# A change to a kernel

A Trainium2 kernel in raw Bass for eight cores. Each change is traced through the code before it is run; then its result is given, and at the end why.

## The inputs

From the reference program:

~~~python
D_MODEL = 1024
BATCH = 8
SEQ = 2048
DEPTH = 1
CHUNK = 64
N_MEM = 256
HEAD_DIM = 64
D_MIX = D_MODEL
FOX_HEADS = D_MIX // 2 // HEAD_DIM
CHK_HEADS = D_MIX // 2 // HEAD_DIM
D_FOX = FOX_HEADS * HEAD_DIM
D_CHK = CHK_HEADS * HEAD_DIM
LEFT_CHUNKS = 8
BAND = (LEFT_CHUNKS + 1) * CHUNK
MAX_REL = 128
N_REL = 2 * MAX_REL + 1
Q_BLOCK = 128
MEM_HEADS = 4
MEM_HEAD_DIM = D_MODEL // MEM_HEADS
D_FF = 4 * D_MODEL
EPS = 1e-6
D_IN = 3 * D_FOX + FOX_HEADS + 3 * D_CHK
def setup_inputs(seed: int = 0) -> dict:
    key = jax.random.key(seed)
    ks = jax.random.split(key, 24)
    f32 = jnp.float32
    def w(k, shape, fan_in):
        return jax.random.normal(k, shape, f32) * fan_in ** -0.5
    def gain(k, n):
        return 1.0 + 0.05 * jax.random.normal(k, (DEPTH, n), f32)
    return {
        'x': jax.random.normal(ks[0], (BATCH, SEQ, D_MODEL), f32),
        'mem': jax.random.normal(ks[1], (BATCH, N_MEM, D_MODEL), f32),
        'w_in': w(ks[2], (DEPTH, D_MODEL, D_IN), D_MODEL),
        'b_fgt': 3.0 + 0.1 * jax.random.normal(ks[3], (DEPTH, FOX_HEADS), f32),
        'rel_bias': 0.2 * jax.random.normal(ks[4], (DEPTH, CHK_HEADS, N_REL), f32),
        'g_fox_out': gain(ks[5], D_FOX),
        'g_chk_out': gain(ks[6], D_CHK),
        'w_out': w(ks[7], (DEPTH, D_MIX, D_MODEL), D_MIX),
        'g_mix_pre': gain(ks[8], D_MODEL),
        'g_mix_post': gain(ks[9], D_MODEL),
        'g_mem_kv': gain(ks[10], D_MODEL),
        'w_mq': w(ks[11], (DEPTH, D_MODEL, D_MODEL), D_MODEL),
        'w_mk': w(ks[12], (DEPTH, D_MODEL, D_MODEL), D_MODEL),
        'w_mv': w(ks[13], (DEPTH, D_MODEL, D_MODEL), D_MODEL),
        'w_mo': w(ks[14], (DEPTH, D_MODEL, D_MODEL), D_MODEL),
        'g_mem_pre': gain(ks[15], D_MODEL),
        'g_mem_post': gain(ks[16], D_MODEL),
        'w_ff1': w(ks[17], (DEPTH, D_MODEL, D_FF), D_MODEL),
        'w_ff2': w(ks[18], (DEPTH, D_FF, D_MODEL), D_FF),
        'g_ff_pre': gain(ks[19], D_MODEL),
        'g_ff_post': gain(ks[20], D_MODEL),
    }
~~~

## The kernel

This version passes the check below. Parts that the changes do not touch are left out, as marked.

~~~python
import numpy as np
from contextlib import ExitStack
import concourse.bass as bass
import concourse.mybir as mybir
from concourse.bass_utils import run_bass_kernel_spmd
F32 = mybir.dt.float32
BF16 = mybir.dt.bfloat16
AF = mybir.ActivationFunctionType
ALU = mybir.AluOpType
EPS = 1e-6
S_TOK = 2048
D = 1024
NSB = 4
D_IN = 3080
NW = 3
BANKS = {"before": {"L": (0, 1, 2, 3, 4, 5)},
         "first": {"L": (0, 1), "S": (2, 3, 4, 5)},
         "middle": {"L": (0, 1, 2, 3), "S": (4, 5), "F": (0, 1, 2, 3)},
         "last": {"L": (4, 5, 6, 7), "S": (4, 5), "F": (0, 1, 2, 3)}}
GROUPS = [("fq", 0), ("fk", 512), ("fv", 1024), ("cq", 1544), ("ck", 2056), ("cv", 2568)]
def host_consts():
    c = np.zeros((128, 896), np.float32)
# ... lines 23 to 33 left out
def rel_layout(rel):
    p, q = np.arange(128)[:, None], np.arange(128)[None, :]
    idx = np.concatenate([128 - p + q, np.minimum(256 - p + q, 256)], axis=1)
    return np.ascontiguousarray(rel[:, idx].transpose(1, 0, 2))
def attn_items(I, kind):
    if kind == "fox":
        return [(e, j) for j in range(4 * I + 4) for e in range(2)]
    jl = list(range(max(0, 4 * I - 4), 4 * I + 4))
    first = max(4 * I - 1, 0)
    jl.remove(first)
    return [(e, j) for j in [first] + jl for e in range(2)]
def attn_cols(I, kind, j):
    if kind == "fox":
        return max(j - 4 * I, 0) * 128, 512
    lo, hi = max(j, 4 * I), min(j + 4, 4 * I + 3)
    return (lo - 4 * I) * 128, (hi - 4 * I + 1) * 128
def attn_masks(I, kind, j):
    if kind == "fox":
        r = j - 4 * I
        return [(r * 128, 128, "tri", 0)] if r >= 0 else []
    lo, hi = max(j, 4 * I), min(j + 4, 4 * I + 3)
    out = []
    near = [a for a in (j, j + 1) if lo <= a <= hi]
    if near:
        out.append(((near[0] - 4 * I) * 128, 128 * len(near), "E01", (near[0] - j) * 128))
    if lo <= j + 4 <= hi:
        out.append(((j + 4 - 4 * I) * 128, 128, "m4", 0))
    return out
def attention(J):
    flat = []
    for kind in ("fox", "chk"):
        for m in range(4):
            js = [j for e, j in attn_items(J, kind) if e == 0]
            flat += [(kind, m, j, j == js[-1]) for j in js]
    ahead = 2 if J == 0 else 1
    slots, later = [], []
    for i in range(len(flat) + ahead):
        units, hold, extra = [], 0, []
        before = flat[i - ahead] if i >= ahead else None
        cur = flat[i] if i < len(flat) else None
        if before:
            kind, m, j, last = before
            units += [("sb", J, kind, m, e, j) for e in range(2)]
            if last:
                if kind == "chk":
                    units += [u for us in later for u in us]
                    later = []
                units.append(("nm", J, kind, m))
                hold = 2 if J else 1
        if cur:
            units += [("sa", J, cur[0], cur[1], e, cur[2]) for e in range(2)]
        if before and before[3]:
            if kind == "fox":
                extra = [("pj", J, "cq", m)]
                if m == 3:
                    later = [[("sq", J, kind, 0), ("sq", J, kind, 1)], [("sq", J, kind, 2), ("sq", J, kind, 3)],
                             [("gf", J, kind)], [("gd", J, kind, 0), ("gd", J, kind, 1)], [("gd", J, kind, 2), ("gd", J, kind, 3)]]
            else:
                later.append([("sq", J, kind, m)])
        elif later:
            units += later.pop(0)
        slots.append((units, hold, extra))
    later += [[("gf", J, "chk")], [("gd", J, "chk", 0), ("gd", J, "chk", 1)], [("gd", J, "chk", 2), ("gd", J, "chk", 3)]]
    return slots, later
def site_beats(I, site, nxt, fill):
    def op(t, h):
        return ("op", I, site, t, h)
    ob = [("ob", I, site, t) for t in range(4)]
    xa = [("xa", nxt, I, t) for t in range(4)]
    xb = [("xb", nxt, I, t) for t in range(4)]
    tr = [("tr", nxt, I, t) for t in range(4)]
    beats = [[op(0, 0)], [op(0, 1)], [ob[0], op(1, 0)], [xa[0], op(1, 1)], [xb[0], ob[1], op(2, 0)], [tr[0], xa[1], op(2, 1)],
             [xb[1], ob[2], op(3, 0)], [tr[1], xa[2], op(3, 1)]]
    a = [("q" if nxt == "mem" else "f1", I, c, 0) for c in range(3)]
    if fill:
        border = [[xb[2], ob[3], fill[0]], [tr[2], xa[3], fill[1]], [a[0], xb[3], fill[2]], [a[1], tr[3], fill[3]]]
    else:
        border = [[xb[2], ob[3]], [tr[2], xa[3], a[0]], [a[1], xb[3]], [a[2], tr[3]]]
    return [(0.6, b) for b in beats] + [(0.8 if fill else 1.0, b) for b in border]
def front_beats(I):
    J = I + 1
    beats = []
    fill = {name: [("pj", J, name, c) for c in range(4)] if J < NSB else [] for name in ("fv", "ck", "cv")}
    if I < 0:
        first = fill
        fill = {name: [("pj", 1, name, c) for c in range(4)] for name in ("ck", "cv")}
        beats += [(1.0, [("pj", 1, "fk", c)]) for c in range(4)]
        beats += [(0.3, [("fg", 1)])] + [(1.0, [u]) for u in first["ck"]] + [(0.2, [("cs", 1)])]
        beats += [(1.0, [u] + ([("e01",)] if u[3] == 1 else [])) for u in first["cv"]]
        beats += [(1.0, [("pj", 1, "fv", c)]) for c in range(4)]
        beats += [(1.0, [u]) for u in fill["ck"]]
        beats += [(1.0, [("xa", "kv", 0, mt), ("xb", "kv", 0, mt), fill["cv"][mt]]) for mt in range(2)]
        beats += [(1.0, [("tr", "kv", 0, mt), fill["cv"][2 + mt]]) for mt in range(2)]
        beats += [(0.5, [("kk", dc)]) for dc in range(8)]
        return beats
    if I == 0:
        fill = {"ck": [], "cv": [("vv", mt, h) for h in range(2) for mt in range(2)]}
    beats += [(1.0, ([("fo", I - 1, 3)] if c == 0 and I else []) + [u]) for c, u in enumerate(fill["ck"])]
    beats += site_beats(I, "mix", "mem", fill["cv"])
    beats += [(1.0, [("q", I, dc) + ((1,) if dc < (2 if fill["cv"] else 3) else ())]) for dc in range(4)] + [(0.5, [("ms", I, 0)])]
    beats += [(1.0, [("q", I, dc)]) for dc in range(4, 6)] + [(0.5, [("ms", I, 1)])]
    beats += [(1.0, [("q", I, dc)]) for dc in range(6, 8)] + [(0.5, [("ms", I, 2)]), (0.8, [("mp", I, 0)]), (0.5, [("ms", I, 3)])]
    beats += [(0.8, [("mp", I, hd)]) for hd in range(1, 4)]
    return beats + site_beats(I, "mem", "ff", [])
def f1_beats(I):
    beats = []
    for f in range(32):
        units = []
        if I + 2 < NSB and f in (2, 6, 10, 14):
            units += [("xa", "mix", I + 2, f // 4), ("xb", "mix", I + 2, f // 4)]
        if I + 2 < NSB and f in (4, 8, 12, 16):
            units += [("tr", "mix", I + 2, f // 4 - 1)]
        beats.append((1.0, units + [("f1", I, f) + ((1,) if f < 3 else ())]))
    return beats
def f2_beats(I):
    beats = []
    for half in range(2):
        for kg in range(4):
            for t in range(4):
                units = [("f2", I, half, kg, t)]
                if half == 1 and kg == 3 and t:
                    units.append(("fo", I, t - 1))
                beats.append((1.0, units))
    return beats
def merge(slots, beats):
    out, more = [], []
    rate = len(slots) / sum(w for w, _ in beats)
    due, hold, at = 1.0, 0, 0
    for w, units in beats:
        while due >= 1.0 and hold <= 0 and at < len(slots):
            own, hold, extra = slots[at]
            out += own
            more += extra
            hold -= len(extra)
            at += 1
            due -= 1.0
        out += units + more
        more = []
        hold -= 1
        due += rate * w
    for units, _, extra in slots[at:]:
        out += units + extra
    return out
def projections(J):
    fq, fk, fv = [[("pj", J, name, c) for c in range(4)] for name in ("fq", "fk", "fv")]
    if J == 0:
        xab = [[("xa", "mix", 1, t), ("xb", "mix", 1, t)] for t in range(4)]
        tr = [("tr", "mix", 1, t) for t in range(4)]
        return ([("fg", J), fq[0], fq[1], ("cs", J), fq[2], fq[3]] + xab[0] + fk[0:1] + xab[1] + fk[1:2] + tr[0:1] + fk[2:3] + xab[2] + tr[1:2] +
                [("bi", J)] + fk[3:4] + fv[0:1] + xab[3] + tr[2:3] + fv[1:3] + tr[3:4] + fv[3:4])
    if J == 1:
        return [("phase", "middle")] + fq + [("bi", J)]
    return ([("ones",)] if J == 2 else []) + [("fg", J), fq[0], fq[1], ("cs", J), fq[2], fq[3]] + fk[0:2] + [("bi", J)] + fk[2:4] + fv
def schedule():
    seq = []
    for t in range(4):
        seq += [("xa", "mix", 0, t), ("xb", "mix", 0, t), ("tr", "mix", 0, t)]
    later = []
    for J in range(NSB):
        pos = dict(zip((2, 6, 8, 10), later))
        for i, u in enumerate(projections(J)):
            seq += pos.pop(i, []) + [u]
        seq += [u for units in pos.values() for u in units]
        slots, later = attention(J)
        seq += [("phase", "first")] if J == 0 else []
        I = J - 1
# ... lines 200 to 203 left out
    I = NSB - 1
    rest = [(1.0, units) for units in later]
    for w, units in front_beats(I):
        rest.append((0.5 if units[-1][0] == "op" else 1.5 if w == 1.0 and units[-1][0] != "q" else 0.6, units))
    sums = [(units, 0, []) for _, units in f2_beats(I - 1)]
    seq += [("phase", "last")] + [u for units, _, _ in sums[:3] for u in units] + merge(sums[3:], rest) + [("fo", I - 1, 3)]
    for _, units in f1_beats(I) + f2_beats(I):
        seq += units
    return seq + [("fo", I, 3)]
def slab_of(J, name):
    return ("in", 0 if J == 1 and name in ("fk", "fv", "ck", "cv") else J, name)
def tables(seq):
    n, top = {}, {}
# ... lines 217 to 225 left out
    def signal(name, label):
        top[name] = top.get(name, 0) + 1
        n[name, label] = top[name]
        at[name, label] = here
    def sits(label, done, ring="L"):
        b = min([x for x in BANKS[phase][ring] if x not in held], key=lambda x: used[x])
        bank[label], bank_before[label] = b, last_done[b]
        used[b], last_done[b] = len(bank), done
    def holds(kind, size, label, done):
        r = tmps.setdefault(kind, [])
        tmp[label] = len(r) % size
        tmp_before[label] = r[len(r) - size] if len(r) >= size else None
        r.append(done)
    def slab(key, done):
        if key not in slabs:
            slabs.append(key)
        slab_end[key] = done
    for here, u in enumerate(seq):
        k = u[0]
        part = u[3] if k in ("q", "f1") and len(u) == 4 else None
        if part == 0:
            slab(("q", u[1], u[2] // 4) if k == "q" else ("f1", u[1], u[2] // 4), None)
            opened.append(u[0:3])
            if k == "q":
                ev[u[0:3]] = "dv_ev"
                sits(u[0:3], ("dv_ev", u[0:3]))
            else:
                sits(u[0:3], ("ac_rl", u[1:3]))
            held.append(bank[u[0:3]])
            continue
        elif part == 1:
            u = u[0:3]
            held.remove(bank[u])
        if k == "phase":
            phase = u[1]
            if phase == "last":
                last_done[6] = last_done[7] = ("dv_nr", (NSB - 1, "chk", 3))
        elif k == "xa":
            xn_no[u[1:]] = len(xn_no)
            signal("ac_xr", u[1:])
        elif k == "xb":
            signal("dv_xn", u[1:])
        elif k == "tr":
            signal("pe_tr", u[1:])
            signal("dv_tr", u[1:])
            sits(u, ("dv_tr", u[1:]))
        elif k in ("kk", "vv", "pj", "q"):
            signal("pe_pj", u)
            both = k in ("kk", "vv") or (k == "pj" and u[2] in ("fq", "fk", "fv"))
            ev.setdefault(u, "ac_ev" if both and len(ev) % 2 == 0 else "dv_ev")
            signal(ev[u], u)
            if u not in opened:
                sits(u, (ev[u], u), "S" if sums else "L")
            if k != "pj" or u[2] != "cq" or u[1] == 0:
                key = {"kk": ("k", u[1] // 4), "vv": ("v", u[-1]), "pj": slab_of(u[1], u[2]) if k == "pj" else 0, "q": ("q", u[1], u[-1] // 4 if k == "q" else 0)}[k]
                slab(key, ("pe_pj", u))
        elif k == "fg":
            signal("pe_fg", u[1])
            signal("dv_fl", u[1])
            signal("ac_gl", u[1])
            signal("dv_fn", u[1])
            sits(u, ("dv_fl", u[1]))
        elif k == "cs":
            signal("pe_cs", u[1])
            signal("dv_cs", u[1])
            sits(u, ("dv_cs", u[1]))
        elif k == "bi":
            signal("dv_bi", u[1])
        elif k == "sa":
            signal("pe_s", u[1:])
            signal("ac_ex", u[1:])
            if attn_masks(u[1], u[2], u[5]):
                signal("dv_mk", u[1:])
            sits(u, ("ac_ex", u[1:]), "S")
            holds(*(("pt", 4) if u[1] else ("pt first", 8)), u[1:], ("pe_pv", u[1:]))
        elif k == "sb":
            signal("pe_pv", u[1:])
        elif k == "nm":
            signal("ac_nr", u[1:])
            signal("dv_nr", u[1:])
            holds("rd", 1, u, ("dv_nr", u[1:]))
        elif k == "sq":
            signal("ac_sq", u[1:])
        elif k == "gf":
            signal("pe_gf", u[1:])
            signal("ac_gr", u[1:])
            sits(u, ("ac_gr", u[1:]), "S")
            holds("lnv", 1, u, ("dv_gd", u[1:] + (3,)))
        elif k == "gd":
            signal("dv_gd", u[1:])
        elif k == "op":
            signal("pe_op", u[1:])
            signal("ac_ps", u[1:])
            signal("dv_pg", u[1:])
            sits(u, ("dv_pg", u[1:]))
            holds("op", 4, u, ("dv_po", u[1:4]))
            slab(("out" if u[2] == "mix" else "mo", u[1], u[4]), ("pe_op", u[1:]))
            if u[4] == 1:
                signal("dv_pa", u[1:4])
        elif k == "ob":
            signal("ac_pr", u[1:])
            signal("dv_po", u[1:])
        elif k == "ms":
            for mt in range(2):
                signal("pe_ms", u[1:] + (mt,))
                signal("ac_me", u[1:] + (mt,))
                sits(u + (mt,), ("ac_me", u[1:] + (mt,)))
        elif k == "mp":
            signal("pe_mn", u[1:])
            signal("ac_mr", u[1:])
            sits(u, ("ac_mr", u[1:]))
            holds("mrd", 2, u, ("dv_mo", u[1:] + (1,)))
            for c in range(2):
                signal("pe_mv", u[1:] + (c,))
                signal("dv_mo", u[1:] + (c,))
                sits(u + (c,), ("dv_mo", u[1:] + (c,)))
        elif k == "f1":
            signal("pe_f1", u[1:])
            signal("ac_rl", u[1:])
            signal("dv_f1", u[1:])
            if u not in opened:
                sits(u, ("ac_rl", u[1:]))
            holds("ff", 2, u, ("dv_f1", u[1:]))
            slab(("f1", u[1], u[2] // 4), ("pe_f1", u[1:]))
        elif k == "f2":
# ... lines 351 to 356 left out
            if kg == 3:
                signal("ac_fs", (I, half, t))
                signal("dv_fg", (I, half, t))
                if half == 1:
                    holds("ff", 2, ("f2", I, half, t), ("dv_fo", (I, t)))
        elif k == "ones":
            signal("dv_ones", 1)
            signal("dv_ones", 2)
# ... lines 365 to 384 left out
    for J in range(1, NSB):
# ... lines 386 to 389 left out
    return dict(n=n, names=sorted(top), bank=bank, bank_before=bank_before, tmp=tmp, tmp_before=tmp_before, loads=loads,
                slab_at=slab_at, ones_after=ones_after, xn_no=xn_no, ev=ev)
class Once:
    def __init__(self, eng):
        self.eng = eng
        self.seen = {}
    def wait_ge(self, sem, val):
        if self.seen.get(sem.name, 0) < val:
            self.seen[sem.name] = val
            self.eng.wait_ge(sem, val)
def build():
    nc = bass.Bass("TRN2", target_bir_lowering=False)
    SEQ = schedule()
    T = tables(SEQ)
    n, tmp_of, slab_at = T["n"], T["tmp"], T["slab_at"]
    def din(name, shape):
        return nc.dram_tensor(name, shape, F32, kind="ExternalInput").ap()
# ... lines 407 to 429 left out
    out_d = nc.dram_tensor("out", [S_TOK, D], F32, kind="ExternalOutput").ap()
    es = ExitStack()
    def sb(name, shape, dt):
        return es.enter_context(nc.sbuf_tensor(name, shape, dt))
# ... lines 434 to 443 left out
    GC = dict(mix=0, mem=8, ff=16, kv=24, fox=32, chk=36)
# ... lines 445 to 459 left out
    rd = sb("rd", [128, 512], F32)
# ... lines 461 to 471 left out
    bank = [es.enter_context(nc.psum_tensor(f"bank{i}", [128, 512], F32)) for i in range(8)]
    fv_slots = fv[:].rearrange("p a m e d -> p (a m e d)").rearrange("p (k n) -> p k n", n=512)
    def slots_of(I, slot, cnt):
        return (fv_slots if I == NSB - 1 else arena)[:, slot:slot + cnt, :].rearrange("p a b -> p (a b)")
    def mem_pt(I, hd, mt):
        return slots_of(I, 2 * hd + mt, 1)
    def mem_rd(u):
        return slots_of(u[1], 8 + 2 * tmp_of[u], 2).bitcast(F32)
    def op_tmp(u):
        return slots_of(u[1], 12 + 2 * tmp_of[u], 2).bitcast(F32)
    def xnp(site, I, t):
        no = T["xn_no"][site, I, t]
        return slots_of(0 if site == "mix" else I, (16 if no in (2, 3) else 20) + 2 * (no % 2), 2)
    def arena_f32(slot, cnt):
        return arena[:, slot:slot + cnt, :].rearrange("p a b -> p (a b)").bitcast(F32)
# ... lines 487 to 494 left out
    RT = xresf[:, 2048:4096].rearrange("p (h q) -> p h q", h=8)
# ... lines 496 to 504 left out
    s = {k: es.enter_context(nc.semaphore(k)) for k in T["names"]}
    ac_own = es.enter_context(nc.semaphore("ac_own"))
    dv_own = es.enter_context(nc.semaphore("dv_own"))
    d = {k: es.enter_context(nc.semaphore("d_" + k)) for k in
# ... lines 509 to 511 left out
    def bank_of(label):
        return bank[T["bank"][label]]
    def bcast_row(ap1d, cnt):
        return bass.AP(tensor=ap1d.tensor, offset=0, ap=[[0, 128], [1, cnt]])
    def wview(w):
        return w.rearrange("(kc p) n -> p kc n", p=128)
    w_in_v = wview(w_in_d)
    w2_v = wview(w_ff2_d)
    def slab_src(key):
        kind = key[0]
        if kind == "in":
            c0 = dict(GROUPS)[key[2]]
            return w_in_v[:, :, c0:c0 + 512]
        if kind == "f1":
            return wview(w_ff1_d)[:, :, key[2] * 512:(key[2] + 1) * 512]
        if kind == "f2":
            return w2_v[:, key[3] * 8:(key[3] + 1) * 8, key[2] * 512:(key[2] + 1) * 512]
        w = {"k": w_mk_d, "v": w_mv_d, "out": w_out_d, "q": w_mq_d, "mo": w_mo_d}[kind]
        return wview(w)[:, :, key[-1] * 512:(key[-1] + 1) * 512]
    def gain_row(I, site):
        i = ("mix", "mem", "ff").index(site)
        if I < NSB - 1:
            return gbc, d["gbc"], 16 * (3 * I + i + 1)
        return (gbc, d["gbc"], 16 * (3 * I + 1)) if site == "ff" else (gbc_last, d["gbc_last"], 16 * (i + 1))
    def xr(I, t):
        return (xres_last if I == NSB - 1 else xres)[:, t, :]
    def xs_buf(J, t):
        return xfirst[t] if J == 0 or (J == 1 and t >= 2) else xstage[t % 2]
    def xs_ready(J, t):
        if J == 0 or (J == 1 and t >= 2):
            return d[f"xf{t}"], 16 * (J + 1)
        return d[f"xs{t % 2}"], 16 * (1 if J == 1 else 2 * J - 2 + t // 2)
    def slab_buf(key):
        return wsl[slab_at[key][0]]
    def slab_sem(key):
        return d[f"w{slab_at[key][0]}"], 16 * slab_at[key][1]
    def k_ready(I, kind, m):
        name = "fk" if kind == "fox" else "ck"
        return ("pj", I, name, m)
    def gcol_load(eng, k, dram, cnt):
        src = bass.AP(tensor=dram.tensor, offset=0, ap=[[1, 128], [128, cnt]])
        eng.dma_start(out=gcol[:, GC[k]:GC[k] + cnt], in_=src, allow_slow_non_contiguous=True).then_inc(d["g_" + k], 16)
    def pe_program(eng):
        pe = Once(eng)
        def take_bank(label):
            before = T["bank_before"][label]
            if before is not None:
                pe.wait_ge(s[before[0]], n[before])
            return bank_of(label)
        def token_cols(u):
            return (0, 512) if len(u) == 3 else (256 * u[3], 256 * u[3] + 256)
        def mm(out, pairs, first=True, last=True):
            inst = None
            for i, (l, r) in enumerate(pairs):
                inst = eng.matmul(out, lhsT=l, rhs=r, start=(first and i == 0), stop=(last and i == len(pairs) - 1))
            return inst
        def tr(u):
            _, site, I, t = u
            pe.wait_ge(s["dv_xn"], n["dv_xn", u[1:]])
            b = take_bank(u)[:].bitcast(BF16).rearrange("p (c q) -> p c q", c=8)
            xn = xnp(site, I, t)
            inst = None
            for c in range(8):
                inst = eng.transpose(b[:, c, :], xn[:, c * 128:(c + 1) * 128], ident_bf)
            inst.then_inc(s["pe_tr"], 1)
        def kk(u):
            dc = u[1]
            wt = slab_buf(("k", dc // 4))
            pe.wait_ge(*slab_sem(("k", dc // 4)))
            pe.wait_ge(s["dv_tr"], n["dv_tr", ("kv", 0, 1)])
            b = take_bank(u)
            mm(b[:, 0:256], [(wt[:, k, (dc % 4) * 128:(dc % 4) * 128 + 128], memT[:, k, 0:256]) for k in range(8)]).then_inc(s["pe_pj"], 1)
        def vv(u):
            _, mt, h = u
            wt = slab_buf(("v", h))
            pe.wait_ge(*slab_sem(("v", h)))
            b = take_bank(u)
            mm(b[:, :], [(memT[:, k, mt * 128:(mt + 1) * 128], wt[:, k, :]) for k in range(8)]).then_inc(s["pe_pj"], 1)
        def fg(u):
            I = u[1]
            pe.wait_ge(d["wfg"], 16)
            b = take_bank(u)
            inst = None
            for t in range(4):
                pe.wait_ge(s["dv_tr"], n["dv_tr", ("mix", I, t)])
                inst = mm(b[:, t * 8:(t + 1) * 8], [(hT[I][:, k, t * 128:(t + 1) * 128], wfg[:, k, :]) for k in range(8)])
            inst.then_inc(s["pe_fg"], 1)
        def cs(u):
            I = u[1]
            pe.wait_ge(d["cf"], 16)
            pe.wait_ge(s["dv_fn"], n["dv_fn", I])
            b = take_bank(u)
            inst = None
            for t in range(4):
                mm(b[:, 16 * t:16 * t + 8], [(tri_f, fl[:, t, :])])
                inst = mm(b[:, 16 * t + 8:16 * t + 16], [(ones_f, fl[:, t, :])])
            inst.then_inc(s["pe_cs"], 1)
        def pj(u):
            _, I, name, c = u
            if name == "cq" and I:
# ... lines 612 to 623 left out
            inst.then_inc(s["pe_pj"], 1)
        def sa(u):
            _, I, kind, m, e, j = u
            q = ("pj", I, "fq" if kind == "fox" else "cq", m)
# ... lines 628 to 640 left out
        def sb_(u):
# ... lines 642 to 644 left out
            if g not in G_seen:
                G_seen.append(g)
                if len(G_seen) > 1:
                    pe.wait_ge(s["dv_nr"], n["dv_nr", G_seen[-2]])
            if attn_masks(I, kind, j):
                pe.wait_ge(s["dv_mk"], n["dv_mk", u[1:]])
# ... lines 651 to 655 left out
            O = bank[6 + e]
# ... lines 657 to 660 left out
        def gf(u):
            _, I, kind = u
            pe.wait_ge(s["ac_sq"], n["ac_sq", (I, kind, 3)])
            b = take_bank(u)
            off = 0 if kind == "fox" else 4
            mm(b[:, :], [(ones_bf, yT[I][:, off + m, :]) for m in range(4)]).then_inc(s["pe_gf"], 1)
# ... lines 667 to 681 left out
        def q(u):
            _, I, dc = u[0:3]
            c0, c1 = token_cols(u)
            wt = slab_buf(("q", I, dc // 4))
            pe.wait_ge(*slab_sem(("q", I, dc // 4)))
            pe.wait_ge(s["dv_tr"], n["dv_tr", ("mem", I, c1 // 128 - 1)])
            b = take_bank(u[0:3]) if c0 == 0 else bank_of(u[0:3])
            inst = mm(b[:, c0:c1], [(wt[:, k, (dc % 4) * 128:(dc % 4) * 128 + 128], h2T[I][:, k, c0:c1]) for k in range(8)])
            if c1 == 512:
                inst.then_inc(s["pe_pj"], 1)
        def ms(u):
            _, I, hd = u
            for c in range(2):
                for lab in (("q", I, 2 * hd + c), ("kk", 2 * hd + c)):
                    pe.wait_ge(s[T["ev"][lab]], n[T["ev"][lab], lab])
            for mt in range(2):
                b = take_bank(u + (mt,))
                mm(b[:, :], [(kmT[:, 2 * hd + c, mt * 128:(mt + 1) * 128], qT[I][:, 2 * hd + c, :]) for c in range(2)]).then_inc(s["pe_ms"], 1)
        def mp(u):
            _, I, hd = u
            P = [mem_pt(I, hd, mt) for mt in range(2)]
            pe.wait_ge(s["ac_me"], n["ac_me", (I, hd, 1)])
            b = take_bank(u)
            mm(b[:, :], [(ones_bf, P[mt]) for mt in range(2)]).then_inc(s["pe_mn"], 1)
            for lab in [("vv", mt, h) for mt in range(2) for h in range(2)]:
                pe.wait_ge(s[T["ev"][lab]], n[T["ev"][lab], lab])
            for c in range(2):
                b = take_bank(u + (c,))
                col = (2 * hd + c) * 128
                mm(b[:, :], [(vm[:, mt, col:col + 128], P[mt]) for mt in range(2)]).then_inc(s["pe_mv"], 1)
        def f1(u):
            _, I, f = u[0:3]
            c0, c1 = token_cols(u)
            wt = slab_buf(("f1", I, f // 4))
            pe.wait_ge(*slab_sem(("f1", I, f // 4)))
            pe.wait_ge(s["dv_tr"], n["dv_tr", ("ff", I, c1 // 128 - 1)])
            b = take_bank(u[0:3]) if c0 == 0 else bank_of(u[0:3])
            cc = f % 4
            inst = mm(b[:, c0:c1], [(wt[:, k, cc * 128:(cc + 1) * 128], h3T[I][:, k, c0:c1]) for k in range(8)])
            if c1 == 512:
                inst.then_inc(s["pe_f1"], 1)
        def f2(u):
            _, I, half, kg, t = u
            pe.wait_ge(*slab_sem(("f2", I, half, kg)))
            pe.wait_ge(s["dv_f1"], n["dv_f1", (I, kg * 8 + 7)])
            lab = ("f2", I, half, t)
            b = take_bank(lab) if kg == 0 else bank_of(lab)
            wt = slab_buf(("f2", I, half, kg))
            mm(b[:, :], [(arena[:, kg * 8 + i, t * 128:(t + 1) * 128], wt[:, i, :]) for i in range(8)],
               first=(kg == 0), last=(kg == 3)).then_inc(s["pe_f2"], 1)
        pe.wait_ge(d["cbf"], 16)
        parts = dict(tr=tr, kk=kk, vv=vv, fg=fg, cs=cs, pj=pj, sa=sa, sb=sb_, gf=gf, op=op, q=q, ms=ms, mp=mp, f1=f1, f2=f2)
# ... lines 734 to 736 left out
    def act_program(eng):
# ... lines 738 to 740 left out
        def chain(inst):
            inst.then_inc(ac_own, 1)
            own[0] += 1
        def settle():
            act.wait_ge(ac_own, own[0])
        def xa(u):
            _, site, I, t = u
            no = T["xn_no"][u[1:]]
# ... lines 749 to 763 left out
            eng.activation(out=r, in_=l, func=AF.Exp, scale=-0.5).then_inc(s["ac_xr"], 1)
        def e01(u):
            act.wait_ge(s_setup, 1)
            eng.activation(out=E01[:, :, :], in_=RT, func=AF.Exp).then_inc(s_setup_a, 1)
        def evac(u):
            if T["ev"][u] != "ac_ev":
                return
# ... lines 771 to 778 left out
            else:
# ... lines 780 to 784 left out
                elif name in ("fv", "cv"):
                    src = b[:, :].rearrange("p (m e d) -> p m e d", m=4, e=2, d=64)
                    dst = fv[:, 4 * I + c, :, 0:3:2, :] if name == "fv" else cv[:, (4 * I + c) % 8, :, 0:3:2, :]
                    act.wait_ge(s["dv_ones"], n["dv_ones", 2 if name == "fv" and I >= 2 else 1])
                    eng.copy(out=dst, in_=src).then_inc(s["ac_ev"], 1)
                else:
                    dst = fkT[:, c, I * 512:(I + 1) * 512] if name == "fk" else ckT[:, c, (I % 2) * 512:(I % 2) * 512 + 512]
                    eng.copy(out=dst, in_=b[:, :]).then_inc(s["ac_ev"], 1)
        def fg(u):
            I = u[1]
            act.wait_ge(s["dv_fl"], n["dv_fl", I])
            chain(eng.activation(out=fl[:], in_=fl[:], func=AF.Exp, scale=-1.0))
            settle()
            eng.activation(out=fl[:], in_=fl[:], func=AF.Ln, bias=1.0, scale=1.0).then_inc(s["ac_gl"], 1)
        def sa(u):
            _, I, kind, m, e, j = u
            h = 2 * m + e
# ... lines 802 to 810 left out
            eng.activation(out=pt_of(u)[:, n0:n1], in_=bank_of(u)[:, n0:n1], func=AF.Exp, bias=bias,
                           scale=1.0).then_inc(s["ac_ex"], 1)
        def nm(u):
            g = u[1:]
            take_tmp(act, u)
            act.wait_ge(s["pe_pv"], n["pe_pv", g + attn_items(g[0], g[1])[-1]])
            eng.activation(out=rd[0:64, :], in_=bank[6][64:128, :], func=AF.Ln)
            chain(eng.activation(out=rd[64:128, :], in_=bank[7][0:64, :], func=AF.Ln))
            settle()
            eng.activation(out=rd[:, :], in_=rd[:, :], func=AF.Exp, scale=-1.0).then_inc(s["ac_nr"], 1)
        def sq(u):
            g = u[1:]
            I, kind, m = g
            act.wait_ge(s["dv_nr"], n["dv_nr", g])
            act.wait_ge(s["pe_pj"], max(n["pe_pj", ("pj", I, name, 3)] for name in ("ck", "cv", "cq")))
            off = 0 if kind == "fox" else 4
            eng.activation(out=yT[I][:, off + m, :], in_=y32[:, m, :], func=AF.Square).then_inc(s["ac_sq"], 1)
        def gf(u):
            take_tmp(act, u)
            act.wait_ge(s["pe_gf"], n["pe_gf", u[1:]])
            chain(eng.activation(out=lnv[:], in_=bank_of(u)[:, :], func=AF.Ln, bias=EPS, scale=1.0 / 512))
            settle()
            eng.activation(out=lnv[:], in_=lnv[:], func=AF.Exp, scale=-0.5).then_inc(s["ac_gr"], 1)
        def op(u):
            _, I, site, t, h = u
            act.wait_ge(s["pe_op"], n["pe_op", u[1:]])
            junk_free()
            eng.activation(out=junk[:], in_=bank_of(u)[:, :], func=AF.Square, accum_out=post_col(site, t, h)).then_inc(s["ac_ps"], 1)
            junk_by[:] = ["ac_ps", n["ac_ps", u[1:]]]
        junk_by = []
        def junk_free():
            if junk_by:
                act.wait_ge(s[junk_by[0]], junk_by[1])
        def ob(u):
            _, I, site, t = u
            act.wait_ge(s["dv_pa"], n["dv_pa", u[1:]])
            chain(eng.activation(out=post_col(site, t, 3), in_=post_col(site, t, 2), func=AF.Ln, bias=EPS, scale=1.0 / D))
            settle()
            eng.activation(out=post_col(site, t, 4), in_=post_col(site, t, 3), func=AF.Exp, scale=-0.5).then_inc(s["ac_pr"], 1)
        def ms(u):
            _, I, hd = u
            for mt in range(2):
                act.wait_ge(s["pe_ms"], n["pe_ms", u[1:] + (mt,)])
                eng.activation(out=mem_pt(I, hd, mt), in_=bank_of(u + (mt,))[:, :], func=AF.Exp).then_inc(s["ac_me"], 1)
        def mp(u):
            take_tmp(act, u)
            mrd = mem_rd(u)
            act.wait_ge(s["pe_mn"], n["pe_mn", u[1:]])
            chain(eng.activation(out=mrd, in_=bank_of(u)[:, :], func=AF.Ln))
            settle()
            eng.activation(out=mrd, in_=mrd, func=AF.Exp, scale=-1.0).then_inc(s["ac_mr"], 1)
        def f1(u):
            rl = f32p[take_tmp(act, u)]
            act.wait_ge(s["pe_f1"], n["pe_f1", u[1:]])
            eng.activation(out=rl[:], in_=bank_of(u)[:, :], func=AF.Relu).then_inc(s["ac_rl"], 1)
        def f2(u):
            _, I, half, kg, t = u
            if kg < 3:
                return
            act.wait_ge(s["pe_f2"], n["pe_f2", u[1:]])
            junk_free()
            eng.activation(out=junk[:], in_=bank_of(("f2", I, half, t))[:, :], func=AF.Square,
                           accum_out=post_col("ff", t, half)).then_inc(s["ac_fs"], 1)
            junk_by[:] = ["ac_fs", n["ac_fs", (I, half, t)]]
        def fo(u):
            _, I, t = u
            act.wait_ge(s["dv_fa"], n["dv_fa", u[1:]])
            chain(eng.activation(out=post_col("ff", t, 3), in_=post_col("ff", t, 2), func=AF.Ln, bias=EPS, scale=1.0 / D))
            settle()
            eng.activation(out=post_col("ff", t, 4), in_=post_col("ff", t, 3), func=AF.Exp, scale=-0.5).then_inc(s["ac_fr"], 1)
# ... lines 881 to 884 left out
        parts = dict(xa=xa, e01=e01, kk=evac, vv=evac, pj=evac, q=evac, fg=fg, sa=sa, nm=nm, sq=sq, gf=gf, op=op, ob=ob, ms=ms, mp=mp,
                     f1=f1, f2=f2, fo=fo)
# ... lines 887 to 889 left out
    def begun(u):
        return u[0] in ("q", "f1") and len(u) == 4 and u[3] == 0
    def whole(u):
        return u[0:3] if u[0] in ("q", "f1") else u
    def post_col(site, t, i):
        c = 24 + 20 * ("mix", "mem", "ff").index(site) + 5 * t + i
        return stat[:, c:c + 1]
    def xn_col(no, i):
        c = 3 * (no % 8) + i
        return stat[:, c:c + 1]
    def pt_of(u):
        return (ptile if u[1] else pt_first)[tmp_of[u[1:]]]
    def norm_src(site, I, t):
        if site == "mix":
            return xs_buf(I, t)
        return xres[:, t, :] if site == "kv" else xr(I, t)
    def take_tmp(eng, label):
        before = T["tmp_before"][label]
        if before is not None:
            eng.wait_ge(s[before[0]], n[before])
        return tmp_of[label]
    def dve_program(eng):
        dve = Once(eng)
        own = [0]
        def chain(inst):
            inst.then_inc(dv_own, 1)
            own[0] += 1
        def settle():
            dve.wait_ge(dv_own, own[0])
        def xb(u):
            _, site, I, t = u
            no = T["xn_no"][u[1:]]
            dve.wait_ge(s["ac_xr"], n["ac_xr", u[1:]])
            eng.tensor_scalar(out=xnp(site, I, t), in0=norm_src(site, I, t), scalar1=xn_col(no, 2), scalar2=None,
                              op0=ALU.mult).then_inc(s["dv_xn"], 1)
        def tr(u):
            _, site, I, t = u
            g0 = GC[site]
            gb = gcol[:, g0:g0 + 8].unsqueeze(2).to_broadcast([128, 8, 128])
            dst = memT if site == "kv" else dstT[site][I]
            dve.wait_ge(d["g_" + site], 16)
            dve.wait_ge(s["pe_tr"], n["pe_tr", u[1:]])
            b = bank_of(u)[:].bitcast(BF16).rearrange("p (c q) -> p c q", c=8)
            eng.tensor_tensor(out=dst[:, :, t * 128:(t + 1) * 128], in0=b, in1=gb, op=ALU.mult).then_inc(s["dv_tr"], 1)
        def e01(u):
            dve.wait_ge(d["cch"], 16)
            dve.wait_ge(d["RT"], 16)
            eng.tensor_tensor(out=RT, in0=RT, in1=cch[:, :].unsqueeze(2).to_broadcast([128, 8, 256]), op=ALU.subtract).then_inc(s_setup, 1)
            dve.wait_ge(d["cbf"], 16)
            dve.wait_ge(s_setup_a, 1)
            eng.tensor_tensor(out=E01[:, :, 0:128], in0=E01[:, :, 0:128], in1=m0_bf.unsqueeze(1).to_broadcast([128, 8, 128]),
                              op=ALU.mult).then_inc(s_setup, 1)
        def ones(u):
            end = T["ones_after"]
            dve.wait_ge(s[end[0]], n[end])
            eng.memset(fv[:, 8:16, :, 1, :], 1.0).then_inc(s["dv_ones"], 1)
        def evac(u):
            if T["ev"][u] != "dv_ev":
                return
# ... lines 949 to 956 left out
            else:
                _, I, name, c = u
                if name in ("fq", "cq"):
                    dve.wait_ge(s_zero, 1)
                    eng.tensor_scalar(out=qz[0:64, 2 * c, :], in0=b[0:64, :], scalar1=0.125, scalar2=None, op0=ALU.mult)
                    eng.tensor_scalar(out=qz[64:128, 2 * c + 1, :], in0=b[64:128, :], scalar1=0.125, scalar2=None,
                                      op0=ALU.mult).then_inc(s["dv_ev"], 1)
                elif name in ("fv", "cv"):
                    src = b[:, :].rearrange("p (m e d) -> p m e d", m=4, e=2, d=64)
                    dst = fv[:, 4 * I + c, :, 0:3:2, :] if name == "fv" else cv[:, (4 * I + c) % 8, :, 0:3:2, :]
                    dve.wait_ge(s["dv_ones"], n["dv_ones", 2 if name == "fv" and I >= 2 else 1])
                    eng.tensor_copy(out=dst, in_=src).then_inc(s["dv_ev"], 1)
                else:
                    dst = fkT[:, c, I * 512:(I + 1) * 512] if name == "fk" else ckT[:, c, (I % 2) * 512:(I % 2) * 512 + 512]
                    eng.tensor_copy(out=dst, in_=b[:, :]).then_inc(s["dv_ev"], 1)
        def fg(u):
            I = u[1]
            dve.wait_ge(d["bf"], 16)
            dve.wait_ge(s["pe_fg"], n["pe_fg", I])
            if I:
                dve.wait_ge(s["pe_cs"], n["pe_cs", I - 1])
            eng.tensor_tensor(out=fl[:], in0=bank_of(u)[:, 0:32].rearrange("p (t h) -> p t h", t=4),
                              in1=bfbc[:, :].unsqueeze(1).to_broadcast([128, 4, 8]), op=ALU.add).then_inc(s["dv_fl"], 1)
            dve.wait_ge(s["ac_gl"], n["ac_gl", I])
            eng.tensor_scalar(out=fl[:], in0=fl[:], scalar1=-1.0, scalar2=None, op0=ALU.mult).then_inc(s["dv_fn"], 1)
        def cs(u):
            I = u[1]
# ... lines 984 to 986 left out
            for t in range(4):
                TT = 4 * I + t
                o = 16 * t
                inst = eng.tensor_tensor(out=c_all[:, TT, :], in0=b[:, o:o + 8], in1=carry[:, TT, :], op=ALU.add)
                chain(eng.tensor_tensor(out=carry[:, TT + 1, :], in0=b[:, o + 8:o + 16], in1=carry[:, TT, :], op=ALU.add)) if t < 3 else \
                    eng.tensor_tensor(out=carry[:, TT + 1, :], in0=b[:, o + 8:o + 16], in1=carry[:, TT, :], op=ALU.add).then_inc(s["dv_cs"], 1)
                if t < 3:
                    settle()
        def bi(u):
            I = u[1]
            nj = 4 * I + 4
            dve.wait_ge(s["dv_cs"], n["dv_cs", I])
            if I:
                dve.wait_ge(s["ac_ex"], n["ac_ex", (I - 1, "fox", 3) + attn_items(I - 1, "fox")[-1]])
            eng.tensor_tensor(out=biasI[:, 0:nj, :], in0=carry[:, nj - 2, :].unsqueeze(1).to_broadcast([128, nj, 8]),
                              in1=c_all[:, 0:nj, :], op=ALU.subtract).then_inc(s["dv_bi"], 1)
        def sa(u):
            _, I, kind, m, e, j = u
            masks = attn_masks(I, kind, j)
            if not masks:
                return
            P = pt_of(u)
            dve.wait_ge(d["cbf"], 16)
            if kind == "chk":
                dve.wait_ge(s_setup, 2)
            dve.wait_ge(s["ac_ex"], n["ac_ex", u[1:]])
            inst = None
            for c0, w, which, mc in masks:
                mk = E01[:, 2 * m + e, mc:mc + w] if which == "E01" else mask_bf[which]
                inst = eng.tensor_tensor(out=P[:, c0:c0 + w], in0=P[:, c0:c0 + w], in1=mk, op=ALU.mult)
            inst.then_inc(s["dv_mk"], 1)
        def nm(u):
            g = u[1:]
            I, kind, m = g
            if kind == "chk":
                dve.wait_ge(s["dv_gd"], n["dv_gd", (I, "fox", m)])
            elif I:
                dve.wait_ge(s["dv_gd"], n["dv_gd", (I - 1, "chk", m)])
            dve.wait_ge(s["ac_nr"], n["ac_nr", g])
            eng.tensor_tensor(out=y32[0:64, m, :], in0=bank[6][0:64, :], in1=rd[0:64, :], op=ALU.mult)
            eng.tensor_tensor(out=y32[64:128, m, :], in0=bank[7][64:128, :], in1=rd[64:128, :], op=ALU.mult).then_inc(s["dv_nr"], 1)
        def gd(u):
            _, I, kind, m = u
            g0, off = GC[kind], 0 if kind == "fox" else 4
            dve.wait_ge(d["g_" + kind], 16)
            dve.wait_ge(s["ac_gr"], n["ac_gr", (I, kind)])
            dve.wait_ge(s["dv_nr"], n["dv_nr", (I, kind, m)])
            eng.scalar_tensor_tensor(out=yT[I][:, off + m, :], in0=y32[:, m, :], scalar=gcol[:, g0 + m:g0 + m + 1],
                                     in1=lnv[:], op0=ALU.mult, op1=ALU.mult).then_inc(s["dv_gd"], 1)
        def op(u):
            _, I, site, t, h = u
            row, loaded, cnt = gain_row(I, site)
            dve.wait_ge(loaded, cnt)
            take_tmp(dve, u)
            tmp = op_tmp(u)
            dve.wait_ge(s["ac_ps"], n["ac_ps", u[1:]])
            eng.tensor_tensor(out=tmp, in0=bank_of(u)[:, :], in1=row[:, h * 512:(h + 1) * 512], op=ALU.mult).then_inc(s["dv_pg"], 1)
            if h == 1:
                eng.tensor_tensor(out=post_col(site, t, 2), in0=post_col(site, t, 0), in1=post_col(site, t, 1),
                                  op=ALU.add).then_inc(s["dv_pa"], 1)
        def ob(u):
            _, I, site, t = u
            if site == "mix":
                dve.wait_ge(d[f"xr{t}"], 16 * (I + 1))
            dve.wait_ge(s["dv_pg"], n["dv_pg", u[1:] + (1,)])
            dve.wait_ge(s["ac_pr"], n["ac_pr", u[1:]])
            inst = None
            for h in range(2):
                xs = xr(I, t)[:, h * 512:(h + 1) * 512]
                inst = eng.scalar_tensor_tensor(out=xs, in0=op_tmp(("op", I, site, t, h)), scalar=post_col(site, t, 4), in1=xs,
                                                op0=ALU.mult, op1=ALU.add)
            inst.then_inc(s["dv_po"], 1)
        def mp(u):
            _, I, hd = u
            mrd = mem_rd(u)
            dve.wait_ge(s["ac_mr"], n["ac_mr", u[1:]])
            for c in range(2):
                dve.wait_ge(s["pe_mv"], n["pe_mv", u[1:] + (c,)])
                eng.tensor_tensor(out=oT[I][:, 2 * hd + c, :], in0=bank_of(u + (c,))[:, :], in1=mrd, op=ALU.mult).then_inc(s["dv_mo"], 1)
        def f1(u):
            _, I, f = u
            rl = f32p[tmp_of[u]]
            dve.wait_ge(s["ac_rl"], n["ac_rl", u[1:]])
            eng.tensor_tensor(out=arena[:, f, :], in0=rl[:], in1=rl[:], op=ALU.mult).then_inc(s["dv_f1"], 1)
        def f2(u):
            _, I, half, kg, t = u
            if kg < 3:
                return
            dst = half0[I][:, t, :] if half == 0 else f32p[take_tmp(dve, ("f2", I, half, t))][:]
            row, loaded, cnt = gain_row(I, "ff")
            dve.wait_ge(loaded, cnt)
            dve.wait_ge(s["ac_fs"], n["ac_fs", (I, half, t)])
            eng.tensor_tensor(out=dst, in0=bank_of(("f2", I, half, t))[:, :], in1=row[:, half * 512:(half + 1) * 512],
                              op=ALU.mult).then_inc(s["dv_fg"], 1)
        def fo(u):
            _, I, t = u
            eng.tensor_tensor(out=post_col("ff", t, 2), in0=post_col("ff", t, 0), in1=post_col("ff", t, 1), op=ALU.add).then_inc(s["dv_fa"], 1)
            dve.wait_ge(s["dv_fg"], n["dv_fg", (I, 1, t)])
            dve.wait_ge(s["ac_fr"], n["ac_fr", (I, t)])
            inst = None
            for h in range(2):
                src = half0[I][:, t, :] if h == 0 else f32p[tmp_of[("f2", I, 1, t)]][:]
                xs = xr(I, t)[:, h * 512:(h + 1) * 512]
                inst = eng.scalar_tensor_tensor(out=xs, in0=src, scalar=post_col("ff", t, 4), in1=xs, op0=ALU.mult, op1=ALU.add)
            inst.then_inc(s["dv_fo"], 1)
        eng.memset(fv[:, 0:8, :, 1, :], 1.0)
        eng.memset(cv[:, :, :, 1, :], 1.0).then_inc(s["dv_ones"], 1)
        eng.memset(qz[0:64, 1:8:2, :].bitcast(F32), 0.0)
        eng.memset(qz[64:128, 0:8:2, :].bitcast(F32), 0.0).then_inc(s_zero, 1)
        chain(eng.memset(carry[:, 0, :], 0.0))
        parts = dict(ones=ones, xb=xb, tr=tr, e01=e01, kk=evac, vv=evac, pj=evac, q=evac, fg=fg, cs=cs, bi=bi, sa=sa, nm=nm, gd=gd, op=op, ob=ob, mp=mp,
                     f1=f1, f2=f2, fo=fo)
        for u in SEQ:
            if u[0] in parts and not begun(u):
                parts[u[0]](whole(u))
    def pool_program(eng):
        pool = Once(eng)
        eng.dma_start(out=wfg[:], in_=w_in_v[:, :, 1536:1544]).then_inc(d["wfg"], 16)
        for key, end in T["loads"]:
            if end is not None:
                pool.wait_ge(s[end[0]], n[end])
            if key[0] == "cq":
                eng.dma_start(out=wcq[:], in_=w_in_v[:, :, 1544 + key[2] * 128:1544 + key[2] * 128 + 128]).then_inc(d["wcq"], 16)
            else:
                eng.dma_start(out=slab_buf(key), in_=slab_src(key)).then_inc(slab_sem(key)[0], 16)
    def sp_program(eng):
        sp = Once(eng)
        def load_xs(J, t):
            if J == 1 and t >= 2:
                sp.wait_ge(s["dv_xn"], n["dv_xn", ("mix", 0, t)])
            elif J == 2 and t < 2:
                sp.wait_ge(s["dv_xn"], n["dv_xn", ("mix", 1, t)])
            elif J >= 2:
                sp.wait_ge(s["dv_xn"], n["dv_xn", ("mix", J - 1, t + 2) if t < 2 else ("mix", J, t - 2)])
            rows = slice((4 * J + t) * 128, (4 * J + t + 1) * 128)
            eng.dma_start(out=xs_buf(J, t), in_=x_d[rows, :]).then_inc(xs_ready(J, t)[0], 16)
        def load_xr(I, t):
            eng.dma_start(out=xr(I, t), in_=x_d[(4 * I + t) * 128:(4 * I + t + 1) * 128, :]).then_inc(d[f"xr{t}"], 16)
        def load_gbc(k, dram):
            eng.dma_start(out=gbc[:], in_=bcast_row(dram, D)).then_inc(d["gbc"], 16)
# ... lines 1127 to 1183 left out
    s_setup = es.enter_context(nc.semaphore("dv_setup"))
    s_setup_a = es.enter_context(nc.semaphore("ac_setup"))
    s_zero = es.enter_context(nc.semaphore("dv_zero"))
# ... lines 1187 to 1194 left out
_NC_CACHE = {}
def kernel(**inputs):
# ... lines 1197 to 1199 left out
    B = x.shape[0]
# ... lines 1201 to 1221 left out
~~~

## The check

Each version is built for the chip and then run in the instruction-level simulator with its race detector on. The run must end, and the outputs must be finite and agree with the reference within bounds. A version can fail by a data race, a semaphore race, a deadlock, NaN or inf, wrong values, a read of memory that it has not written, or a refusal by the build. The simulator fills memory that was never written with NaN and refuses most reads of bytes that still belong to an earlier tile.

## Change 1, to the kernel above

~~~diff
--- before.py
+++ after.py
@@ -79,12 +79,13 @@
                     units += [u for us in later for u in us]
                     later = []
                 units.append(("nm", J, kind, m))
+                extra = [("ny", J, kind, m)]
                 hold = 2 if J else 1
         if cur:
             units += [("sa", J, cur[0], cur[1], e, cur[2]) for e in range(2)]
         if before and before[3]:
             if kind == "fox":
-                extra = [("pj", J, "cq", m)]
+                extra.append(("pj", J, "cq", m))
                 if m == 3:
                     later = [[("sq", J, kind, 0), ("sq", J, kind, 1)], [("sq", J, kind, 2), ("sq", J, kind, 3)],
                              [("gf", J, kind)], [("gd", J, kind, 0), ("gd", J, kind, 1)], [("gd", J, kind, 2), ("gd", J, kind, 3)]]
@@ -160,11 +161,13 @@
     rate = len(slots) / sum(w for w, _ in beats)
     due, hold, at = 1.0, 0, 0
     for w, units in beats:
+        out += [u for u in units if u[0] == "xb"]
+        units = [u for u in units if u[0] != "xb"]
         while due >= 1.0 and hold <= 0 and at < len(slots):
             own, hold, extra = slots[at]
             out += own
             more += extra
-            hold -= len(extra)
+            hold -= len([u for u in extra if u[0] == "pj"])
             at += 1
             due -= 1.0
         out += units + more
@@ -302,8 +305,9 @@
             signal("pe_pv", u[1:])
         elif k == "nm":
             signal("ac_nr", u[1:])
+            holds("rd", 1, u, ("dv_nr", u[1:]))
+        elif k == "ny":
             signal("dv_nr", u[1:])
-            holds("rd", 1, u, ("dv_nr", u[1:]))
         elif k == "sq":
             signal("ac_sq", u[1:])
         elif k == "gf":
@@ -1015,7 +1019,7 @@
                 mk = E01[:, 2 * m + e, mc:mc + w] if which == "E01" else mask_bf[which]
                 inst = eng.tensor_tensor(out=P[:, c0:c0 + w], in0=P[:, c0:c0 + w], in1=mk, op=ALU.mult)
             inst.then_inc(s["dv_mk"], 1)
-        def nm(u):
+        def ny(u):
             g = u[1:]
             I, kind, m = g
             if kind == "chk":
@@ -1094,7 +1098,7 @@
         eng.memset(qz[0:64, 1:8:2, :].bitcast(F32), 0.0)
         eng.memset(qz[64:128, 0:8:2, :].bitcast(F32), 0.0).then_inc(s_zero, 1)
         chain(eng.memset(carry[:, 0, :], 0.0))
-        parts = dict(ones=ones, xb=xb, tr=tr, e01=e01, kk=evac, vv=evac, pj=evac, q=evac, fg=fg, cs=cs, bi=bi, sa=sa, nm=nm, gd=gd, op=op, ob=ob, mp=mp,
+        parts = dict(ones=ones, xb=xb, tr=tr, e01=e01, kk=evac, vv=evac, pj=evac, q=evac, fg=fg, cs=cs, bi=bi, sa=sa, ny=ny, gd=gd, op=op, ob=ob, mp=mp,
                      f1=f1, f2=f2, fo=fo)
         for u in SEQ:
             if u[0] in parts and not begun(u):
~~~

### Trace

1. The diff, hunk by hunk.
 - `attention`: `extra = [("ny", J, kind, m)]` for each finished group.
 - `attention`: the fox `pj` of `cq` is now appended to it.
 - `merge`: `xb` units go out ahead of the beat's slots, and `hold` is reduced by `pj` units only.
 - `tables`: `dv_nr` is signalled by `ny`; `rd` is still taken at `nm`.
 - DVE: `nm` is renamed `ny`, reading banks 6 and 7 and `rd`, writing `y32`.
 - DVE `parts`: `ny` replaces `nm`. ACT keeps `nm`.

2. Names and counts. `holds("rd", 1, u, ("dv_nr", u[1:]))` uses the label that ACT's `take_tmp(act, u)` asks for, and its previous entry is `dv_nr` of the preceding group. `signal("dv_nr", ...)` follows `ny` order, which is DVE issue order, so counts and increments agree. Only DVE increments it.

3. Can `ny` be lost? `out += units + more` empties `more` each beat, and the tail does `out += units + extra`. Each of the eight groups per J has one `ny`. For phase `last`, `("dv_nr", (NSB - 1, "chk", 3))` is signalled before use.

4. Can the next group's `sb` precede `ny`? `sb_` waits for `dv_nr` of `G_seen[-2]`. Two slots in one beat would put the second's mask ahead of `ny` on DVE, while PE stood at `sb`: a cycle. For J≥1, fox leaves hold 2−1=1 and chk 2, so the loop stops after `nm`. For J=0, chk leaves 1, but fox leaves 1−1=0 and the loop may continue if `due >= 1`.

5. J=0 by hand. Flat has 32 items, so 34 slots; `front_beats(-1)` weighs 28.5; rate 1.193. Lines 200 to 203, which make the call, are left out; this assumes these beats. Fox `nm` falls in slots 5, 9, 13, 17.
 - Beats 1 to 4 take slots 0 to 3; due is then 1.772. Beat 5 (0.3) takes slot 4, leaving 0.772, then 1.130.
 - Beat 6 takes slot 5, leaving 0.130: stops.
 - Beat 10 (0.2) takes slot 9 at 1.902, leaving 0.902: stops.
 - Beat 14 takes slot 13 at 1.719, leaving 0.719: stops.
 - Beat 16 takes slots 15 and 16 at 2.105, neither with `nm`.
 - Beat 17 takes slot 17 at 1.298, leaving 0.298: stops.
 No fox `nm` shares its beat with the next slot. The margin is 0.098 at slot 9.

6. Units between `nm` and `ny`: the slot's `sa` and the beat's own units. The mask waits for `ac_ex`, ACT's `sa` follows `nm`, and `nm` waits for `pe_pv` of this slot. None needs the pending `dv_nr`. Banks 6 and 7 stay closed to PE until `dv_nr`; DVE reads only after `ac_nr`, so it does not meet ACT there. The Trainium skill's PSUM page says two engines in one bank and quadrant collide without arbitration; these two waits prevent it.

7. Readers of `y32`. `sq` waits for `dv_nr`; its slot comes in a later beat than `ny`. For chk, `ny` waits for `dv_gd` of fox, whose units were flushed before `nm`. `gd` itself follows `ac_gr`, after all `sq` reads.

8. Hoisted `xb` now precedes its own `xa` in two places: kv beats and `f1_beats` at f=2, 6, 10, 14. DVE stands at `ac_xr` until ACT passes the slot. Does ACT then need a DVE increment from behind `xb`? With one slot, `sb` needs the mask of an earlier slot, and `sa` needs earlier evacuations. With two slots at lookahead 1, the second `sb` would need a mask behind `xb` if its item has one: a cycle.
 - kv: step 5 continued reaches due 1.456 and 1.649 at beats 23 and 24, slots 24 and 25, one each, with lookahead 2.
 - J=1: 65 slots over 30+32+32=94, rate 0.69. f=2 to 14 lies near slots 22 to 31, within fox; hold 1 never skips a beat, so due stays below 2.
 - J=2: 81 slots over 98, rate 0.83, f=14 near slot 40 of fox's 48. Single slots again.
 The omitted merge call limits this to the printed beat functions.

9. Buffers of the hoisted `xb`. `xnp` has two slots, protected by the earlier DVE `tr` waiting for `pe_tr`. No beat holds both `tr` and `xb`, so no `tr` is crossed. `xb[t]` reads rows written by `ob[t]` in an earlier beat. In the last merge, `xa[t]` is one beat before `xb[t]`, so f2 slots cannot block it.

10. Weighing. The riskiest access is `xb` placed before its `xa`; one slot per such beat, with masks from earlier slots, closes it. The J=0 hold of 0 closes by the due values. A pass is forecast, with the unseen merge call as the main doubt.

Verdict before the run: it passes the check (chance of passing: 85 in 100).

### Result

The version deadlocked.

~~~text
DeadlockException: Deadlock detected!
simulate(): machine quiescent with 5 timeline(s) still parked — deadlock:
  Core 0: PE waits for DVE, DVE waits for ACT, ACT waits for PE.
  Core 0: PE is stuck at I-3888 (EventSemaphore, just before kernel.py:570): dv_mk (Sem124) is 226 and must be >= 227. DVE I-11919 (TensorTensor, kernel.py:1020) would add 1, but comes 3 instructions after I-11916, where DVE is stuck; 125 more instructions would add to it.
  Core 0: DVE is stuck at I-11916 (EventSemaphore, just before kernel.py:927): ac_xr (Sem113) is 33 and must be >= 34. ACT I-9157 (Activation, kernel.py:768) would add 1, but comes 11 instructions after I-9146, where ACT is stuck; 16 more instructions would add to it.
  Core 0: ACT is stuck at I-9146 (EventSemaphore, just before kernel.py:815): pe_s (Sem144) is 324 and must be >= 325. PE I-3893 (Matmult, kernel.py:570) would add 1, but comes 5 instructions after I-3888, where PE is stuck; 219 more instructions would add to it.
  Core 0: PL is stuck at I-13021 (EventSemaphore, just before kernel.py:1115): pe_f1 (Sem134) is 46 and must be >= 48. PE I-3904 (Matmult, kernel.py:570) would add 1, but comes 16 instructions after I-3888, where PE is stuck; 81 more instructions would add to it.
  Core 0: SP is stuck at I-13215 (EventSemaphore, just before kernel.py:1178): dv_fo (Sem122) is 4 and must be >= 5. DVE I-12113 (TensorScalarPtr, kernel.py:1094) would add 1, but comes 197 instructions after I-11916, where DVE is stuck; 11 more instructions would add to it.
~~~

## Trying a fix

`ac_xr` 34 is ("mix", 3, 3), in beat f=14 of `f1_beats(1)`. In J=2, `pe_s` 325 is flat item 66 (192+133), and `dv_mk` 227 is the first mask of item 65 (192+35). So slots 65 and 66 share that beat: DVE stands at the hoisted `xb` before mask 65, PE needs that mask in slot 66's `sb`, and ACT needs slot 66's scores before reaching `xa`. Step 8 named this cycle but placed f=14 in fox. Slot 64 holds the chk `nm`; its hold of 2 skips a beat, and `due` likely passes 2 (the merge call is left out). The fault is hoisting `xb` above its own `xa`. A repair must keep such pairs behind the slots, kv beats included, and hoist only where `xa` came in an earlier beat; changing rates would merely move the coincidence.

~~~diff
--- before.py
+++ after.py
@@ -162,6 +162,7 @@
     due, hold, at = 1.0, 0, 0
     for w, units in beats:
-        out += [u for u in units if u[0] == "xb"]
-        units = [u for u in units if u[0] != "xb"]
+        early = [u for u in units if u[0] == "xb" and ("xa",) + u[1:] not in units]
+        out += early
+        units = [u for u in units if u not in early]
         while due >= 1.0 and hold <= 0 and at < len(slots):
             own, hold, extra = slots[at]
~~~

In kv and `f1_beats` beats the order returns to slots, `xa`, `xb`, so masks 65 and 66 precede the DVE wait whatever the slot count. In `site_beats` every `xb` is still hoisted, its `xa` being a beat earlier. Counts are rebuilt from the same order. The restored `xb` precedes a pending `ny`, but ACT reaches its `xa` without that `ny`. A fault in J=3, which the run had not reached, is the remaining doubt. Chance of passing: 88 in 100.

The patched version passed the check.

The run confirms that with `xb` kept beside its `xa` the kernel ends with right values in the simulator; it was not run on a chip. The patch cures the fault and gives up the hoist in the kv and `f1_beats` beats. It leaves the fox `hold` of 0 in J = 0, where only `due` keeps a later slot ahead of `ny` out of the beat; `merge` could keep it at 1. The try guessed at the left-out merge call. Its "must" is too strict: placing `xa` ahead of the slots together with its `xb` would also break this cycle (not run), and the kv beats, with one slot each, had not failed.

## Why change 1 failed

The rule, from the code and the message: each engine issues in order and stops at its wait, so a consumer may be moved past other units only if neither its producer, nor anything that the producer's engine must finish before it, needs the work of the consumer's engine in those units. Here `xa` itself needs no mask, but the scores that ACT waits for ahead of it do. In the passing kernel `xa` and `xb` both followed the slots, so the masks came first. A chip would likely hang too (not run), since the Trainium skill's hang page lists unsatisfiable waits as a cause.

The trace in hindsight. Step 8 went wrong. It named the right cycle, then closed it with "f=14 near slot 40 of fox's 48".

That placed 32 `f2` beats after `f1_beats(1)`. The printed `f1` overwrites `arena[:, f, :]`, which `f2` reads, and the last phase merges `f2_beats(I - 1)` first, so the 32 beats in J = 2 are likely `f2_beats(0)` and come before. The message agrees: `dv_fo` already stands at 4, so every `fo` of I = 0 had run. The weight ahead of f = 14 is then 32 + 34 + 14 = 80, giving 1 + 80·81/98 = 67.12. Slot 64 is taken at f = 12 and f = 13 is skipped; with 65 slots taken, due is 2.12, and two slots follow. "Single slots again" is false.

The J = 1 rate is likely false as well: in the same order `f2_beats(0)` belongs to J = 2, so the total is 62 and the rate 65/62, above 1. On that count f = 2 to 14 of J = 1 falls near slots 33 to 46, among the chk slots whose `nm` leaves hold 2, so "within fox" and "due stays below 2" do not hold either. Step 10's reliance on one slot per beat falls with it. Step 5's due values recount correctly. The patched version no longer depends on the slot count for a pair of `xa` and `xb` in one beat.

To carry over. When a unit is hoisted past others in a merged schedule and its producer stays behind, count the slots in that beat with every hold applied and with the beats in their true order. A skipped beat can put two slots into the next one even where the rate is below 1.
